# A change to a kernel

A Trainium2 kernel in raw Bass. Each change is traced through the code before it is run; then its result is given, and at the end why.

## The inputs

From the reference program:

~~~python
D_MODEL = 1024
BATCH = 1
SEQ = 256
DEPTH = 1
HEAD_DIM = D_MODEL // 16
N_FOX_HEADS = 8
N_MOBA_HEADS = 8
FOX_WIDTH = N_FOX_HEADS * HEAD_DIM
MOBA_WIDTH = N_MOBA_HEADS * HEAD_DIM
IN_COLS = 3 * FOX_WIDTH + N_FOX_HEADS + 3 * MOBA_WIDTH + 2 * D_MODEL
Q_BLOCK = 128
MOBA_BLOCK = 256
MOBA_TOPK = 3
MOBA_Q_CHUNK = 32
PEER_HEADS = 8
PEER_N_KEYS = 128
PEER_N_EXPERTS = PEER_N_KEYS * PEER_N_KEYS
PEER_TOPK = 16
PEER_QUERY_DIM = 256
PEER_HALF = PEER_QUERY_DIM // 2
PEER_TOKEN_CHUNK = 128
EPS = 1e-6
NEG = -1e30
kernel_name = "hybrid_fox_moba_peer_adaln_block"
_drawn_inputs = setup_inputs
def setup_inputs(seed: int = 0) -> dict:
    key = jax.random.key(seed)
    ks = jax.random.split(key, 20)
    D = D_MODEL
    nrm = lambda k, shape, s: jax.random.normal(k, shape, jnp.float32) * s
    return {
        "x": nrm(ks[0], (BATCH, SEQ, D), 1.0),
        "c": nrm(ks[1], (BATCH, D), 1.0),
        "w_ada": nrm(ks[2], (DEPTH, D, 6 * D), D ** -0.5),
        "b_ada": nrm(ks[3], (DEPTH, 6 * D), 0.02),
        "norm1_g": 1.0 + nrm(ks[4], (DEPTH, D), 0.05),
        "w_in": nrm(ks[5], (DEPTH, D, IN_COLS), D ** -0.5),
        "b_fgate": jnp.linspace(1.0, 4.0, N_FOX_HEADS, dtype=jnp.float32)[None, :] + nrm(ks[6], (DEPTH, N_FOX_HEADS), 0.1),
        "fox_q_g": 1.0 + nrm(ks[7], (DEPTH, HEAD_DIM), 0.05),
        "fox_k_g": 1.0 + nrm(ks[8], (DEPTH, HEAD_DIM), 0.05),
        "moba_q_g": 1.0 + nrm(ks[9], (DEPTH, HEAD_DIM), 0.05),
        "moba_k_g": 1.0 + nrm(ks[10], (DEPTH, HEAD_DIM), 0.05),
        "w_up_fox": nrm(ks[11], (DEPTH, FOX_WIDTH, D), FOX_WIDTH ** -0.5),
        "w_up_moba": nrm(ks[12], (DEPTH, MOBA_WIDTH, D), MOBA_WIDTH ** -0.5),
        "w_out": nrm(ks[13], (DEPTH, D, D), D ** -0.5),
        "norm2_g": 1.0 + nrm(ks[14], (DEPTH, D), 0.05),
        "w_peer_q": nrm(ks[15], (DEPTH, D, PEER_HEADS * PEER_QUERY_DIM), D ** -0.5),
        "peer_sub_keys": nrm(ks[16], (DEPTH, PEER_HEADS, 2, PEER_N_KEYS, PEER_HALF), PEER_HALF ** -0.5),
        "peer_u": nrm(ks[17], (DEPTH, PEER_N_EXPERTS, D), D ** -0.5),
        "peer_v": nrm(ks[18], (DEPTH, PEER_N_EXPERTS, D), (PEER_HEADS * PEER_TOPK) ** -0.5),
    }
def setup_inputs(seed=0):
    import zlib
    import numpy as np
    out = dict(_drawn_inputs(seed))
    spreads = {}
    factors = {'b_ada': 3.555,
     'norm1_g': 3.81,
     'fox_q_g': 8.0,
     'fox_k_g': 8.0,
     'moba_q_g': 8.0,
     'moba_k_g': 8.0,
     'norm2_g': 7.963}
    for name, (base, spread) in spreads.items():
        noise = np.random.default_rng([zlib.crc32(name.encode()), seed]).standard_normal(out[name].shape)
        drawn = base * np.exp(spread * noise) if base else spread * noise
        out[name] = jnp.asarray(drawn.astype(out[name].dtype))
    for name, factor in factors.items():
        out[name] = (out[name] * factor).astype(out[name].dtype)
    return out
~~~

## The kernel

This version passes the check below. Parts that the changes do not touch are left out, as marked.

~~~python
import math
from contextlib import ExitStack
import concourse.bass as bass
from concourse import mybir
F32 = mybir.dt.float32
F32R = mybir.dt.float32r
U32 = mybir.dt.uint32
I32 = mybir.dt.int32
ALU = mybir.AluOpType
ACT = mybir.ActivationFunctionType
AX_X = mybir.AxisListType.X
P = 128
EPS = 1e-6
NEG = -1e30
HD = 64
HEADS = 8
TOPK = 16
LISTS = 2 * HEADS
WIDE = 4
NARROW = 4
NCAND = WIDE * TOPK + (TOPK - WIDE) * NARROW
NW = 4
NHI = 6
NLO = 4
ND = 8
NB = 6
NS = 3
QA, VA, KA, QB, KB, VB = range(6)
QK = (QA, KA, QB, KB)
NZ_QKV = 6
LAG = 2
HEAD_PAIRS = HEADS // 2
LOW_ROW = 32
NZ = 10
NGATE = NZ - NZ_QKV
ADA = 12
ADA_FIRST = 4
ADA_PE = ((5, 6, 7), (5, 6, 7), (5, 6, 7), (3, 6, 7))
PLAIN = 4
MOD_ROW = (0, 2, 1, 4)
ADA_DURING = {QA: 4, KA: 5}
ITEMS = [(t, g, p) for t in range(2) for g in range(2) for p in range(HEAD_PAIRS)]
ALL_STEPS = len(ITEMS) + LAG + 1
ADA_LATE = {3: 6, 6: 7, 10: 8, 14: 9, 16: 10}
ADA_LAST = 11
ADA_LATE_FIRST = min(ADA_LATE.values())
ADA_STEP = (3, 3, 3, 3, 2, 2, 2, 2, 2, 2, 2, 2, 3, 3, 3, 3, 3, 3, 2)
GATE_STEP = (2, 2, 2, 2, 2, 3, 3, 2, 2, 1, 1, 2, 1, 1, 1, 2, 2, 1, 0)
PAIRS = TOPK // 2
OUT_WIDTH = (256, 512)
EARLY = 8
ROWS = 2 * HEADS * TOPK
SPLIT = 2
PARTED = 5
ALONE = 4
GROUPS = [[(0, 1), (1, 1), (2, 2), (4, 2), (6, 2)], [(0, 2), (2, 2), (4, 2), (6, 2)]]
SLOT = {
    "h2T1": 2,
    "queries": ((None, 1, 3, 5, 13, 16, 25, 28), (7, 10, 19, 22, 31, 34, 37, 40)),
    "keys": ((None, 2, 6, 18, 30), (42, 50, 58, 70)),
    "pairs": ((None, 2, 8, 20, 32), (44, 52, 60, 72)),
    "experts": ((None, 3, 10, 22, 34), (46, 54, 62, 74)),
}
NORM2_ROOT = 1
BUFFERS = [("R2a", 0), ("R2b", 0), ("R3a", 0), ("R3b", 0), ("G", 0), ("R0a", 0), ("R0b", 0), ("R1a", 0),
           ("R1b", 0), ("W", 12), ("X", 13), ("V", 52), ("S", 53), ("E", 76), ("Ka", 88), ("Kb", 89)]
def plan_buffers():
    order, waiting = [], list(BUFFERS)
    fills, last, table = {}, {}, []
    for n in range(ROWS):
        if n == PARTED:
            table.append(("parts", 0, None))
            continue
        while waiting and waiting[0][1] <= n:
            order.insert(0, waiting.pop(0)[0]) if n else order.append(waiting.pop(0)[0])
        name = order.pop(0)
        order.append(name)
        table.append((name, fills.get(name, 0), last.get(name)))
        fills[name] = fills.get(name, 0) + 1
        last[name] = n
    return table
def lay(behind, slot, stage):
    behind.setdefault(slot, []).append(stage)
def scored(t, m):
    if t == 0 and m < 2:
        return [m]
    return [m - 1, m] if m % 2 == 1 else []
def z_order(tiles):
    items = []
    behind = []
    for c in range(NZ_QKV):
        items += [("z", c, t) for t in range(tiles)]
        if c - 1 in ADA_DURING:
            items.append(("ada", ADA_DURING[c - 1]))
        if c == QA:
            items.append("f")
        if c == KB:
            items.append("Fcol")
    return items
def query_items(t, m):
    return [("qp", t, m)] + [("sc", t, m)] * (len(scored(t, m)) > 0)
def psum_plan(tiles):
    items = [("xT", t, h) for t in range(tiles) for h in range(2)]
# ... lines 104 to 121 left out
    for t in range(tiles):
        later += [(slot, 1, query_items(t, m)) for m, slot in enumerate(SLOT["queries"][t]) if slot is not None]
    for _, _, keys in sorted(later, key=lambda entry: entry[:2]):
        items += keys
    return {key: n for n, key in enumerate(items)}
def gate_blocks(u):
    return range(sum(GATE_STEP[:u]), sum(GATE_STEP[:u + 1]))
def block_kernel(nc, x, small, b_ada, b_fgate, norm2_g, ada_t, in_t, up_t, out_t, peer_t, keys_t, peer_uv, out):
    T, D = x.shape[1], x.shape[2]
    TILES = T // P
    KD = D // P
    HALF = D // 2
    NG = TILES * HEADS
    GW = HEADS * HD
# ... lines 136 to 138 left out
    assert sum(ADA_STEP) == (ADA - ADA_LATE_FIRST) * KD and len(ADA_STEP) == ALL_STEPS
    assert TILES == 2 and KD == 8 and GW == 512 and NG * TOPK == ROWS
    chunks = [("ada", n) for n in range(ADA_FIRST)]
    chunks += [("z", QA), ("z", VA), ("ada", 4), ("z", KA), ("ada", 5), ("z", QB), ("z", KB), ("z", VB)]
# ... lines 143 to 147 left out
    with ExitStack() as ctx:
        def sb(name, shape, dt=F32):
            return ctx.enter_context(nc.sbuf_tensor(name, shape, dt))
        def sem(name):
            return ctx.enter_context(nc.semaphore(name))
# ... lines 153 to 155 left out
        with ExitStack() as first:
            def sb_first(name, shape):
                return first.enter_context(nc.sbuf_tensor(name, shape, F32R))
# ... lines 159 to 197 left out
        wf = sm[:, 76:140].rearrange("p (k h) -> p k h", h=HEADS)
        group_no = {(t, n): n + t * len(GROUPS[0]) for t in range(TILES) for n in range(len(GROUPS[t]))}
        silu = sb("silu", [P, KD])
        mod = sb("mod", [P, 16])
# ... lines 202 to 220 left out
        i16 = sb("i16", [P, LISTS, TOPK], U32)
        tv = sb("tv", [P, 2, TOPK])
        pos = sb("pos", [P, 2 * TOPK], U32)
        gsum = sb("gsum", [P, 2, HEADS])
        g_sb = sb("g_sb", [P, NG * TOPK])
# ... lines 226 to 231 left out
        banks = [ctx.enter_context(nc.psum_tensor(f"bank{b}", [P, 512], F32)) for b in range(NB)]
        ps_y = ctx.enter_context(nc.psum_tensor("ps_y", [P, D], F32))
# ... lines 234 to 248 left out
        def uv_row(n):
            return places[table[n][0]]
        def u_row(n):
            return parted_u if n == PARTED else uv_row(n)[:, 0:D]
        def v_row(n):
            return parted_v if n == PARTED else uv_row(n)[:, D:2 * D]
        halves = peer_uv.rearrange("r (a d) -> (r a) d", d=D)
        def blocks_of(place):
            return place.rearrange("p (k n) -> p k n", n=512)
# ... lines 258 to 263 left out
        def peer_block(m, k):
            return next(run[:, k - first, :] for run, first in zip(peer_runs[m], peer_from[m]) if k < first + run.shape[1])
# ... lines 266 to 286 left out
        s_dve = sem("dve_step")
# ... lines 288 to 323 left out
        s_g0 = sem("top_scores_shifted")
        s_g1 = sem("top_scores_exp")
# ... lines 326 to 334 left out
        s_gelu = sem("gelu_ready")
        s_ew = sem("expert_weights_ready")
# ... lines 337 to 342 left out
        def bank(key):
            if key in turned_no:
                n = turned_no[key] % 2
                return ps_y[:, n * 512:(n + 1) * 512]
            return banks[plan[key] % NB]
        def await_item(eng, key):
            if key in turned_no:
                eng.wait_ge(s_turned, turned_no[key] + 1)
            else:
                eng.wait_ge(s_item, plan[key] + 1)
        def read(ins, key):
            return ins.then_inc(s_turned_read if key in turned_no else s_bank[plan[key] % NB], 1)
        def await_read(eng, key):
            if key in turned_no:
                eng.wait_ge(s_turned_read, turned_no[key] + 1)
            else:
                eng.wait_ge(s_bank[plan[key] % NB], plan[key] // NB + 1)
        def await_chunk_read(eng, n):
            what, m = chunks[n]
            if what == "ada" and m < ADA_FIRST:
                eng.wait_ge(s_summed, m + 1)
            elif what == "ada":
                eng.wait_ge(s_acc, m + 1)
            elif m == QA:
                await_item(eng, ("z", QA, TILES - 1))
            else:
                eng.wait_ge(s_w_lo, (m + 1) * KD - PLAIN)
        def await_block(eng, j):
            n, k = j // KD, j % KD
            if k < KD - 1:
                eng.wait_ge(s_w_used, n * (KD - 1) + k + 1 - PLAIN)
            elif n < NZ_QKV:
                await_item(eng, ("z", n, TILES - 1))
            else:
                eng.wait_ge(s_gate, (n - NZ_QKV + 1) * TILES)
# ... lines 378 to 390 left out
        def gates_done(u):
            return [n // KD * TILES + t for n in gate_blocks(u) if n % KD == KD - 1 for t in range(TILES)]
        block = ctx.enter_context(nc.Block())
        @block.sync
        def _(sp):
            def chunk(n):
                what, m = chunks[n]
                if n >= NW:
                    await_chunk_read(sp, n - NW)
                dst = ring[:, n % NW, :, :]
                src = {"ada": ada_t, "z": in_t, "up": up_t, "out": out_t}[what][m]
                sp.dma_start(dst, src).then_inc(s_chunk[n % NW], 16)
            def peer_run(m, r):
                first, last = peer_from[m][r:r + 2]
                sp.dma_start(peer_runs[m][r], peer_t[m, :, first:last, :]).then_inc(s_peer[m], 16)
# ... lines 406 to 413 left out
            for r, at in zip(MOD_ROW, (2, 3, 4, 5)):
                sp.dma_start(rows[0:1, r, :], b_ada[0:1, at * D:(at + 1) * D]).then_inc(s_bias, 16)
            for n in range(ADA_FIRST, len(chunks)):
                chunk(n)
# ... lines 418 to 507 left out
        def _(dve):
            steps = [0]
            def link(ins):
                steps[0] += 1
                ins.then_inc(s_dve, 1)
                dve.wait_ge(s_dve, steps[0])
            roots = [0]
            def inverse_root(n, count):
                v, r, q, m = (nrm[:, j, 0:count] for j in range(4))
                roots[0] += 1
                dve.tensor_scalar(v, ss[:, 0:count], 1.0 / n, EPS, ALU.mult, ALU.add).then_inc(s_var, 1)
                dve.wait_ge(s_root, roots[0])
                link(dve.reciprocal(r, q))
                link(dve.tensor_tensor(m, r, r, ALU.mult))
                link(dve.tensor_tensor(m, m, v, ALU.mult))
                link(dve.tensor_scalar(m, m, -0.5, 1.5, ALU.mult, ALU.add))
                link(dve.tensor_tensor(v, r, m, ALU.mult))
# ... lines 525 to 545 left out
            def low_parts(first, last):
                for j in range(first, min(last, NZ * KD)):
                    n, k = j // KD, j % KD
                    dve.wait_ge(s_w_hi, j + 1 - PLAIN)
                    if j >= PLAIN + NLO:
                        await_block(dve, j - NLO)
                    w = ring[:, chunk_no["z", n] % NW, k, :]
                    dve.tensor_tensor(w_lo[:, j % NLO, :], w, w_hi[:, j % NHI, :].bitcast(F32),
                                      ALU.subtract).then_inc(s_w_lo, 1)
            def partials_first(n):
                acc = sums_first[:, n % 2, :]
# ... lines 557 to 575 left out
            dve.wait_ge(s_silu, 1)
            dve.tensor_copy(pads[:, 0:KD, middle], silu[:].unsqueeze(2)).then_inc(s_silu, 1)
            for n in (0, 2):
                link(dve.tensor_scalar(gain[:, n:n + 1], gain[:, n:n + 1], -HD ** -0.5, None, ALU.mult))
# ... lines 580 to 601 left out
            def h_low():
                for n in range(KD // 2):
                    cut = slice(2 * n, 2 * n + 2)
                    dve.wait_ge(s_h_hi, n + 1)
                    dve.tensor_tensor(hT_lo[:, cut, :], hT[:, cut, :], hT_hi[:, cut, :].bitcast(F32),
                                      ALU.subtract).then_inc(s_h_lo, 1)
            xs, a, b = fx[0:HEADS, 0, :], fx[0:HEADS, 1, :], f_spare
            def forget_logits():
                dve.wait_ge(s_bf, 16)
                dve.wait_ge(s_zero_f, 2)
                await_item(dve, "f")
                read(dve.tensor_scalar(xs, bank("f")[0:HEADS, 0:T], bf[:, 0:1], None, ALU.add), "f")
                await_read(dve, "f")
                link(dve.scalar_tensor_tensor(out=a, in0=xs, scalar=-1.0, in1=xs, op0=ALU.mult, op1=ALU.min))
                dve.tensor_scalar(xs, xs, 0.0, None, ALU.min).then_inc(s_fneg, 1)
                dve.wait_ge(s_fneg, 1)
            def forget_plus_one():
                dve.wait_ge(s_fexp, 1)
                dve.tensor_scalar(b, b, 1.0, None, ALU.add).then_inc(s_fone, 1)
            def forget_sums():
                dve.wait_ge(s_fln, 1)
                link(dve.tensor_tensor(xs, xs, a, ALU.subtract))
                link(dve.memset(b, 1.0))
                dve.tensor_tensor_scan(a, b, xs, 0.0, ALU.mult, ALU.add).then_inc(s_F, 1)
                dve.wait_ge(s_F_hi, 1)
                dve.tensor_tensor(F_parts[LOW_ROW:LOW_ROW + HEADS, :], a, F_parts[0:HEADS, :].bitcast(F32),
                                  ALU.subtract).then_inc(s_F_lo, 1)
            z_seen = [0]
            def norm_piece(c_, piece):
# ... lines 631 to 675 left out
            def between(u):
                for n in (gate_blocks(u - 1) if u else ()):
                    j = NZ_QKV * KD + NLO + n
                    low_parts(j, j + 1)
                first = ADA_LATE_FIRST * KD + sum(ADA_STEP[:u])
                partials(first, first + ADA_STEP[u])
            def attention():
                for u in range(ALL_STEPS):
                    if u < len(ITEMS):
                        t, g, p = ITEMS[u]
                        nk = (t + 1) * P
                        key = ("S", t, g, p)
                        await_item(dve, key)
                        if u >= NS:
                            await_item(dve, ("PT",) + ITEMS[u - NS])
                        for j in range(2):
                            h = 2 * p + j
                            sl = score[:, u % NS, j, 0:nk]
                            logits = bank(key)[:, j * nk:(j + 1) * nk]
                            if g == 0:
                                ins = dve.scalar_tensor_tensor(out=sl, in0=logits, scalar=fcol[:, t, h:h + 1],
                                                               in1=mask[:, T - nk:T], op0=ALU.subtract, op1=ALU.add)
                            else:
                                ins = dve.scalar_tensor_tensor(out=sl, in0=dist[:, T - nk:T], scalar=slopes[h],
                                                               in1=logits, op0=ALU.mult, op1=ALU.add)
                        read(ins, key)
                        await_read(dve, key)
                        dve.tensor_reduce(mx[:, g, 2 * p:2 * p + 2], score[:, u % NS, :, 0:nk], AX_X,
                                          ALU.min).then_inc(s_sc_max, 1)
                    if 1 <= u <= len(ITEMS):
                        t, g, p = ITEMS[u - 1]
                        dve.wait_ge(s_exp, u)
                        dve.reciprocal(rsum[:, g, 2 * p:2 * p + 2], rsum[:, g, 2 * p:2 * p + 2]).then_inc(s_inv, 1)
                    between(u)
            def norm2_scale():
                for n in (8, 9):
                    await_read(dve, ("ada", n))
                dve.wait_ge(s_g2, 16)
                dve.scalar_tensor_tensor(out=rows[:, 1, :], in0=rows[:, 1, :], scalar=1.0, in1=g2_row,
                                         op0=ALU.add, op1=ALU.mult).then_inc(s_norm2_row, 1)
                dve.wait_ge(s_norm2_row, 1)
            def up(t, c_, g):
                key = ("up", t, c_, g)
                cut = wide[:, c_ * 512:(c_ + 1) * 512]
                to = tmp[:, 0, :] if g else cut
                await_item(dve, key)
                dve.wait_ge(s_sigmoid, 4 * t + 2 * c_ + g + 1)
                if t and g == 0:
                    await_item(dve, ("mixT", t - 1, c_))
                read(dve.tensor_tensor(to, gates[:, t, 2 * g + c_, :], bank(key)[:], ALU.mult), key)
                await_read(dve, key)
                if g:
                    dve.tensor_tensor(cut, cut, to, ALU.add).then_inc(s_xn, 1)
                    dve.wait_ge(s_xn, TILES + t * 2 + c_ + 1)
            def out_part(t, q):
                key = ("o", t, q)
                width = OUT_WIDTH[t]
                cut = slice(q * width, (q + 1) * width)
                product = tmp[:, q % 2, 0:width]
                await_item(dve, key)
                dve.wait_ge(s_x, 32)
                read(dve.tensor_tensor(product, bank(key)[:, 0:width], rows[:, 0, cut], ALU.mult), key)
                await_read(dve, key)
                dve.tensor_tensor(x_sb[:, t, cut], x_sb[:, t, cut], product, ALU.add).then_inc(s_x1, 1)
                dve.wait_ge(s_x1, t * 4 + q + 1)
                link(dve.tensor_tensor(h2[:, t, cut], x_sb[:, t, cut], rows[:, 1, cut], ALU.mult))
            def norm2(t):
                parts = D // OUT_WIDTH[t]
                dve.wait_ge(s_sq4, t * 4 + parts)
                link(dve.tensor_reduce(ss[:, 0:1], sq4[:, 0:parts], AX_X, ALU.add))
                inverse_root(D, 1)
                for h in range(2):
                    cut = slice(h * HALF, (h + 1) * HALF)
                    dve.scalar_tensor_tensor(out=h2[:, t, cut], in0=h2[:, t, cut], scalar=nrm[:, 0, 0:1],
                                             in1=rows[:, 2, cut], op0=ALU.mult, op1=ALU.add).then_inc(s_h2, 1)
                dve.wait_ge(s_h2, 2 * t + 2)
            def top16(values, indices, scores, n, found=0):
                for half in range(2):
                    cut = slice(8 * half, 8 * half + 8)
                    if half >= found:
                        for l in range(n):
                            ins = dve.max(values(l)[:, cut], scores(l))
                        link(ins)
                        for l in range(n):
                            ins = dve.max_index(indices(l)[:, cut], values(l)[:, cut], scores(l))
                        link(ins)
                    if half == 0:
                        for l in range(n):
                            ins = dve.match_replace(scores(l), values(l)[:, cut], scores(l), -3.0e38)
                        link(ins)
            def choose_first():
# ... lines 767 to 779 left out
                link(dve.tensor_tensor(sums8.rearrange("p (a b) -> p a b", b=EARLY),
                                       v16[:, 0, 0:EARLY].unsqueeze(2).to_broadcast([P, EARLY, EARLY]),
                                       v16[:, 1, 0:EARLY].unsqueeze(1).to_broadcast([P, EARLY, EARLY]), ALU.add))
                link(dve.max(tv[:, 0, 0:EARLY], sums8))
                link(dve.max_index(pos[:, 0:EARLY], tv[:, 0, 0:EARLY], sums8))
                link(dve.tensor_scalar(pw[:, 0:EARLY], pos[:, 0:EARLY], 3, None, ALU.logical_shift_right))
                link(dve.tensor_scalar(pw[:, EARLY:2 * EARLY], pos[:, 0:EARLY], EARLY - 1, None, ALU.bitwise_and))
                place = tmp[:, 1, 0:2 * EARLY * EARLY]
                oh = place.rearrange("p (q k r) -> p q k r", q=2, k=EARLY)
                oh2 = place.rearrange("p (k r) -> p k r", r=EARLY)
                link(dve.tensor_tensor(oh2, pw[:, 0:2 * EARLY].unsqueeze(2).to_broadcast([P, 2 * EARLY, EARLY]),
                                       iota_f[:, 0:EARLY].unsqueeze(1).to_broadcast([P, 2 * EARLY, EARLY]), ALU.is_equal))
                link(dve.tensor_tensor(oh, oh, i16f[:, 0:2, 0:EARLY].unsqueeze(2).to_broadcast([P, 2, EARLY, EARLY]),
                                       ALU.mult))
                link(dve.tensor_reduce(pf[:, 0:2 * EARLY], oh2, AX_X, ALU.add))
                dve.scalar_tensor_tensor(out=eid[:, 1:EARLY], in0=pf[:, 1:EARLY], scalar=float(P),
                                         in1=pf[:, EARLY + 1:2 * EARLY], op0=ALU.mult, op1=ALU.add).then_inc(s_eid, 1)
# ... lines 797 to 799 left out
                                      ALU.mult, ALU.add).then_inc(s_parted_id, 1)
            def choose_keys(t, n):
                h, nh = GROUPS[t][n]
                await_read(dve, ("sc", t, h + nh - 1))
                top16(lambda l: v16[:, 2 * h + l, :], lambda l: i16[:, 2 * h + l, :],
                      lambda l: sc[:, (2 * h + l) * P:(2 * h + l + 1) * P], 2 * nh, found=int(t == n == 0))
            def choose_pairs(t, n):
                h, nh = GROUPS[t][n]
                lists = slice(2 * h, 2 * (h + nh))
                s1 = v16[:, lists, :].rearrange("p (h q) k -> p h q k", q=2)
                link(dve.tensor_copy(i16f[:, 0:2 * nh, :], i16[:, lists, :]))
                cd = cand[:, 0:nh, :]
                c1 = cd[:, :, 0:WIDE * TOPK].rearrange("p h (a b) -> p h a b", b=TOPK)
                c2 = cd[:, :, WIDE * TOPK:NCAND].rearrange("p h (a b) -> p h a b", b=NARROW)
                link(dve.tensor_tensor(c1, s1[:, :, 0, 0:WIDE].unsqueeze(3).to_broadcast([P, nh, WIDE, TOPK]),
                                       s1[:, :, 1, :].unsqueeze(2).to_broadcast([P, nh, WIDE, TOPK]), ALU.add))
                link(dve.tensor_tensor(
                    c2, s1[:, :, 0, WIDE:TOPK].unsqueeze(3).to_broadcast([P, nh, TOPK - WIDE, NARROW]),
                    s1[:, :, 1, 0:NARROW].unsqueeze(2).to_broadcast([P, nh, TOPK - WIDE, NARROW]), ALU.add))
                p3 = pos[:, 0:nh * TOPK].rearrange("p (h k) -> p h k", k=TOPK)
                top16(lambda l: tv[:, l, :], lambda l: p3[:, l, :], lambda l: cd[:, l, :], nh)
            def choose_experts(t, n):
                h, nh = GROUPS[t][n]
                nk = nh * TOPK
                tp = tv[:, 0:nh, :]
                at = t * P + h * TOPK
                gt = g_sb[:, at:at + nk].rearrange("p (h k) -> p h k", k=TOPK)
                dve.tensor_tensor(gt, tp, tp[:, :, 0:1].to_broadcast([P, nh, TOPK]),
                                  ALU.subtract).then_inc(s_g0, 1)
                ps = pos[:, 0:nk]
                x, code, ranks = pw[:, 0:nk], pw[:, 2 * TOPK:2 * TOPK + nk], pw[:, 4 * TOPK:4 * TOPK + 2 * nk]
                link(dve.tensor_scalar(x, ps, float(WIDE * TOPK), 0.0, ALU.subtract, ALU.max))
                link(dve.tensor_scalar(x, x, 4 * TOPK - NARROW, None, ALU.bitwise_and))
                link(dve.scalar_tensor_tensor(out=code, in0=x, scalar=float(TOPK // NARROW - 1), in1=ps,
                                              op0=ALU.mult, op1=ALU.add))
                link(dve.tensor_scalar(ranks[:, 0:nk], code, 4, None, ALU.logical_shift_right))
                link(dve.tensor_scalar(ranks[:, nk:2 * nk], code, TOPK - 1, None, ALU.bitwise_and))
                ii = i16f[:, 0:2 * nh, :].rearrange("p (h q) k -> p h q k", q=2)
                place = tmp[:].rearrange("p a n -> p (a n)")[:, 0:2 * nk * TOPK]
                oh = place.rearrange("p (q h k r) -> p q h k r", q=2, h=nh, k=TOPK)
                oh2 = place.rearrange("p (k r) -> p k r", r=TOPK)
                link(dve.tensor_tensor(oh2, ranks.unsqueeze(2).to_broadcast([P, 2 * nk, TOPK]),
                                       iota_f[:].unsqueeze(1).to_broadcast([P, 2 * nk, TOPK]), ALU.is_equal))
                for q in range(2):
                    ins = dve.tensor_tensor(oh[:, q], oh[:, q], ii[:, :, q, :].unsqueeze(2).to_broadcast([P, nh, TOPK, TOPK]),
                                            ALU.mult)
                link(ins)
                link(dve.tensor_reduce(pf[:, 0:2 * nk], oh2, AX_X, ALU.add))
                m, d = pf[:, 0:nk], pf[:, nk:2 * nk]
                new = slice(EARLY if t == n == 0 else 0, nk)
                dve.scalar_tensor_tensor(out=eid[:, at:at + nk][:, new], in0=m[:, new], scalar=float(P), in1=d[:, new],
                                         op0=ALU.mult, op1=ALU.add).then_inc(s_eid, nh)
                dve.wait_ge(s_g1, group_no[t, n] + 1)
                link(dve.tensor_reduce(gsum[:, 0, 0:nh], gt, AX_X, ALU.add))
                link(dve.reciprocal(gsum[:, 1, 0:nh], gsum[:, 0, 0:nh]))
                link(dve.tensor_tensor(gt, gt, gsum[:, 1, 0:nh].unsqueeze(2).to_broadcast([P, nh, TOPK]), ALU.mult))
            behind = {}
            for t in range(TILES):
                for n in range(0 if t else 1, len(GROUPS[t])):
                    lay(behind, SLOT["keys"][t][n], lambda t=t, n=n: choose_keys(t, n))
                    lay(behind, SLOT["pairs"][t][n], lambda t=t, n=n: choose_pairs(t, n))
                    lay(behind, SLOT["experts"][t][n], lambda t=t, n=n: choose_experts(t, n))
            def part_ids():
                dve.wait_ge(s_eid, NG + 1)
                for part in range(2):
                    dve.tensor_scalar(late_id[:, part, :], eid[:, ROWS - SPLIT:ROWS], 2.0, float(part),
                                      ALU.mult, ALU.add).then_inc(s_late_id, 1)
            lay(behind, SLOT["experts"][TILES - 1][-1], part_ids)
            first_behind = {}
            def run(slot):
                for stage in behind.get(slot, ()):
                    stage()
            def dots(pair):
                for n in (2 * pair, 2 * pair + 1):
                    if n == PARTED:
                        dve.wait_ge(s_parted_u, 16)
                    else:
                        dve.wait_ge(s_uv[table[n][0]], 16 * (table[n][1] + 1))
                    at = n % (2 * TOPK)
                    dve.tensor_tensor_reduce(u_row(n), u_row(n), h2[:, n // P, :], 1.0, 0.0,
                                             ALU.mult, ALU.add, adot[:, at:at + 1]).then_inc(s_dot, 1)
            def finish(t):
                for h in range(2):
                    if h == 0:
                        dve.wait_ge(s_half, t + 1)
                    else:
                        dve.wait_ge(s_added, (t + 1) * HEADS * TOPK)
                    cut = slice(h * HALF, (h + 1) * HALF)
                    dve.tensor_tensor(tmp[:, h, :], ps_y[:, cut], rows[:, 4, cut], ALU.mult).then_inc(s_ytaken, 1)
                    dve.wait_ge(s_ytaken, 2 * t + h + 1)
                    dve.tensor_tensor(x_sb[:, t, cut], x_sb[:, t, cut], tmp[:, h, :], ALU.add).then_inc(s_yrow, 1)
                dve.wait_ge(s_yrow, 2 * t + 2)
            attention()
            await_item(dve, ("ada", ADA - 1))
            for c_ in range(2):
                for g in range(2):
                    up(0, c_, g)
            norm2_scale()
            for n in range(4):
                out_part(0, n)
            norm2(0)
            up(1, 0, 0)
            choose_first()
            up(1, 1, 0)
            for c_ in range(2):
                up(1, c_, 1)
            choose_keys(0, 0)
            choose_pairs(0, 0)
            choose_experts(0, 0)
            for half in range(2):
                lay(first_behind, half, lambda half=half: out_part(1, half))
            lay(first_behind, 1, lambda: norm2(1))
            lay(behind, HEADS * PAIRS, lambda: finish(0))
            for pair in range(NG * PAIRS):
                dots(pair)
                for stage in first_behind.get(pair, ()):
                    stage()
                run(pair)
            finish(1)
        @block.scalar
        def _(act):
            rooted = [0]
            def root(count):
                rooted[0] += 1
                act.wait_ge(s_var, rooted[0])
                act.activation(nrm[:, 2, 0:count], nrm[:, 0, 0:count], ACT.Sqrt).then_inc(s_root, 1)
            act.dma_start(bf[:], b_fgate.rearrange("a h -> h a")).then_inc(s_bf, 16)
            act.wait_ge(s_small, 16)
            act.activation(silu[:], cols[:, 0:KD], ACT.Sigmoid).then_inc(s_sig, 1)
            act.wait_ge(s_pool, 1)
            act.activation(root_of_one[:], ones[:, 0:1], ACT.Sqrt).then_inc(s_warm, 1)
            act.wait_ge(s_x, 16)
            for t in range(TILES):
                squared = gates[:, 1, 2 * t:2 * t + 2, :].rearrange("p a n -> p (a n)")
                act.activation(squared, x_sb[:, t, :], ACT.Square, accum_out=ss[:, t:t + 1]).then_inc(s_sq, 1)
            root(TILES)
            act.wait_ge(s_zero_f, 2)
            act.activation(kz[:].rearrange("p g a j t -> p (g a j) t"),
                           fx[:, 0, :].unsqueeze(1).to_broadcast([P, 4 * HEAD_PAIRS, T]), ACT.Copy).then_inc(s_zero_k, 1)
            act.wait_ge(s_summed, ADA_FIRST)
            act.activation(mod_rows, ps_y[0:ADA_FIRST, 0:512], ACT.Copy).then_inc(s_mod_rows, 1)
# ... lines 941 to 949 left out
            def h_high():
                await_read(act, ("xT", 0, 1))
                await_read(act, ("xT", 1, 1))
                for n in range(KD // 2):
                    cut = slice(2 * n, 2 * n + 2)
                    act.activation(hT_hi[:, cut, :], hT[:, cut, :], ACT.Copy).then_inc(s_h_hi, 1)
            def round_weights(first, last):
                for j in range(first, min(last, NZ * KD)):
                    n, k = j // KD, j % KD
                    no = chunk_no["z", n]
                    if k == 0 or j == PLAIN:
                        act.wait_ge(s_chunk[no % NW], 16 * (no // NW + 1))
                    if j >= PLAIN + NHI:
                        await_block(act, j - NHI)
                    act.activation(w_hi[:, j % NHI, :], ring[:, no % NW, k, :], ACT.Copy).then_inc(s_w_hi, 1)
            def forget_exp():
                act.wait_ge(s_fneg, 1)
                act.activation(f_spare, fx[0:HEADS, 1, :], ACT.Exp).then_inc(s_fexp, 1)
            def forget_log():
                act.wait_ge(s_fone, 1)
                act.activation(fx[0:HEADS, 1, :], f_spare, ACT.Ln).then_inc(s_fln, 1)
            def forget_high():
                act.wait_ge(s_F, 1)
                act.activation(F_parts[0:HEADS, :], fx[0:HEADS, 1, :], ACT.Copy).then_inc(s_F_hi, 1)
# ... lines 974 to 990 left out
            def row_out(n):
                key = ("ada", n)
                await_item(act, key)
                r, h = MOD_ROW[(n - ADA_FIRST) // 2], n % 2
                read(act.activation(rows[:, r, h * HALF:(h + 1) * HALF], bank(key)[:], ACT.Copy), key)
# ... lines 996 to 1027 left out
            def between(u):
                for m in gates_done(u):
                    act.wait_ge(s_gate, m + 1)
                    act.activation(gates[:, m % TILES, m // TILES, :], ps_y[:, (m % 2) * 512:(m % 2 + 1) * 512],
                                   ACT.Copy).then_inc(s_gz, 1)
                for n in gate_blocks(u):
                    j = NZ_QKV * KD + NHI + n
                    round_weights(j, j + 1)
                if u in ADA_LATE:
                    row_out(ADA_LATE[u])
            def sigmoids(t):
                act.wait_ge(s_gz, 4 * TILES)
                for c_ in range(2):
                    for g in range(2):
                        z = gates[:, t, 2 * g + c_, :]
                        act.activation(z, z, ACT.Sigmoid).then_inc(s_sigmoid, 1)
# ... lines 1044 to 1077 left out
            def to_tT(t, name, h):
                key = (name, t, h)
                await_item(act, key)
                read(act.activation(tT[:, t, 4 * h:4 * h + 4, :],
                                    bank(key)[:].rearrange("p (a n) -> p a n", n=P), ACT.Copy), key)
            def squares(t, n):
                act.wait_ge(s_x1, 4 * t + n + 1)
                if t:
                    act.wait_ge(s_h2, 2)
                    act.wait_ge(s_sq4, 4 + n)
                cut = slice(n * OUT_WIDTH[t], (n + 1) * OUT_WIDTH[t])
                squared = diag[:, 4:8, :] if t else diag[:, 2 * n:2 * n + 2, :]
                act.activation(squared.rearrange("p a n -> p (a n)"), x_sb[:, t, cut], ACT.Square,
                               accum_out=sq4[:, n:n + 1]).then_inc(s_sq4, 1)
            def warm_root():
                act.activation(root_of_one[:], ones[:, 0:1], ACT.Sqrt).then_inc(s_warm, 1)
# ... lines 1094 to 1110 left out
            def choice(t, n):
                act.wait_ge(s_g0, group_no[t, n] + 1)
                h, nh = GROUPS[t][n]
                gt = g_sb[:, t * P + h * TOPK:t * P + (h + nh) * TOPK]
                act.activation(gt, gt, ACT.Exp).then_inc(s_g1, 1)
            gelus = [0]
            def weights_of(rows_):
# ... lines 1118 to 1120 left out
                act.wait_ge(s_dot, first + count)
                act.activation(gel[:, some], adot[:, at:at + count], ACT.Gelu_apprx_tanh).then_inc(s_gelu, 1)
                gelus[0] += 1
                act.wait_ge(s_gelu, gelus[0])
# ... lines 1125 to 1128 left out
                for n in rows_:
# ... lines 1130 to 1133 left out
                    act.activation(diag[:, n % ND, :], ident[:], ACT.Copy,
                                   scale=ew[:, c_:c_ + 1]).then_inc(s_diag, 1)
            def expert_weights(pair):
                if pair >= NG * PAIRS - ALONE:
                    for n in (2 * pair, 2 * pair + 1):
                        weights_of((n,))
                else:
                    weights_of((2 * pair, 2 * pair + 1))
# ... lines 1142 to 1155 left out
            def run(slot):
                for stage in behind.get(slot, ()):
                    stage()
# ... lines 1159 to 1178 left out
        def _(pe):
            def fill(key):
                n = plan[key]
                if n >= NB:
                    pe.wait_ge(s_bank[n % NB], n // NB)
                return banks[n % NB]
            def done(ins):
                return ins.then_inc(s_item, 1)
            def chunk(key):
                n = chunk_no[key]
                pe.wait_ge(s_chunk[n % NW], 16 * (n // NW + 1))
                return ring[:, n % NW, :, :]
            def turn(key, srcs):
                b = fill(key)
                for j, src in enumerate(srcs):
                    ins = pe.transpose(b[:, j * P:(j + 1) * P], src, ident[:])
                done(ins)
            def ada_row(n):
                pe.wait_ge(s_acc, n + 1)
                done(pe.matmul(fill(("ada", n))[:], ones[:], sums[:, n % 2, :], start=True, stop=True))
            def ada_first(n):
                to = ps_y[0:ADA_FIRST, 0:512]
                mine = slice(ADA_FIRST - 1 - n, 2 * ADA_FIRST - 1 - n)
                pe.wait_ge(s_ada_half if n == ADA_FIRST - 1 else s_chunk[n], 16)
                for k in ADA_PE[n]:
                    if n == ADA_FIRST - 1 and k >= KD // 2:
                        pe.wait_ge(s_chunk[n], 16)
                    pe.matmul(to, pads[:, k, mine], ring[:, n, k, :], start=(n == 0 and k == ADA_PE[0][0]), stop=False)
                pe.wait_ge(s_acc, n + 1)
                pe.matmul(to, pads[:, KD, mine], sums_first[:, n % 2, :], start=False,
                          stop=(n == ADA_FIRST - 1)).then_inc(s_summed, 1)
# ... lines 1210 to 1223 left out
            def h_ready(t, k):
                if k % 4 == 3:
                    await_read(pe, ("xT", t, k // 4))
                else:
                    pe.wait_ge((s_h, s_h1)[t], k // 4 * 3 + k % 4 + 1)
# ... lines 1229 to 1243 left out
            def turn_qk(c_):
                for t in range(TILES):
                    key = ("qkT", c_, t)
                    await_read(pe, ("z", c_, t))
                    n = turned_no[key]
                    if n >= 2:
                        pe.wait_ge(s_turned_read, n - 1)
                    for j in range(4):
                        ins = pe.transpose(bank(key)[:, j * P:(j + 1) * P], qn[:, n % 2, j * P:(j + 1) * P], ident[:])
                    ins.then_inc(s_turned, 1)
# ... lines 1254 to 1283 left out
            def gate_block(n):
                j = NZ_QKV * KD + n
                if n == 0:
                    pe.wait_ge(s_turned_read, len(turned_no))
                elif n % KD == 0:
                    pe.wait_ge(s_gz, n // KD * TILES)
                fast_block(j, [ps_y[:, t * 512:(t + 1) * 512] for t in range(TILES)], s_gate)
            def between(u):
                if u in ADA_LATE:
                    ada_row(ADA_LATE[u])
                for j in gate_blocks(u):
                    gate_block(j)
            pe.wait_ge(s_const, 5)
            pe.wait_ge(s_zero_k, 1)
            def attention():
                for u in range(ALL_STEPS):
                    if u < len(ITEMS):
                        t, g, p = ITEMS[u]
                        nk = (t + 1) * P
                        if t == 0 and p == 0:
                            for n in range(TILES):
# ... lines 1305 to 1309 left out
                        b = fill(("S", t, g, p))
                        ins = pe.matmul(b[:, 0:2 * nk].rearrange("p (j n) -> p j n", j=2), qT[:, g, p, t * P:(t + 1) * P],
                                        kz[:, g, p, :, 0:nk], start=True, stop=(g == 1))
                        if g == 0:
                            for j in range(2):
                                ins = pe.matmul(b[:, j * nk:(j + 1) * nk], sel[:, 2 * p + j, :], F_parts[:, 0:nk],
                                                start=False, stop=(j == 1))
                        done(ins)
                    if 0 <= u - LAG < len(ITEMS):
# ... lines 1319 to 1322 left out
                        for m in range(t + 1):
                            for j in range(2):
                                at = (2 * m + j) * P
                                ins = pe.transpose(b[:, at:at + P], score[:, i % NS, j, m * P:(m + 1) * P], ident[:])
                        done(ins)
                    if 0 <= u - LAG - 1 < len(ITEMS):
# ... lines 1329 to 1338 left out
            def turn_wide(t, h):
                pe.wait_ge(s_xn, TILES + 2 * t + h + 1)
                turn(("mixT", t, h), [wide[:, (4 * h + j) * P:(4 * h + j + 1) * P] for j in range(4)])
            def up(t, c_, g, first=0, last=4):
                await_read(pe, ("y", t, 0, 3))
                await_read(pe, ("y", t, 1, 3))
                w = chunk(("up", g)).rearrange("p (k a) n -> p k (a n)", a=2)
                key = ("up", t, c_, g)
                b = bank(key) if first else fill(key)
                for k in range(first, last):
                    ins = pe.matmul(b[:], yT[:, t, g, k, :], w[:, k, c_ * 512:(c_ + 1) * 512],
                                    start=(k == 0), stop=(k == 3))
                if last == 4:
                    done(ins)
            def out_part(t, q, halves=(0, 1)):
                width = OUT_WIDTH[t]
                w = chunk(("out", q * width // 512))
                at = q * width % 512
                key = ("o", t, q)
                for half in halves:
                    b = bank(key) if half else fill(key)
                    await_read(pe, ("mixT", t, half))
                    for k in range(4 * half, 4 * half + 4):
                        ins = pe.matmul(b[:, 0:width], tT[:, t, k, :], w[:, k, at:at + width],
                                        start=(k == 0), stop=(k == KD - 1))
                if 1 in halves:
                    done(ins)
            def turn_h2(t):
                for h in range(2):
                    pe.wait_ge(s_h2, 2 * t + h + 1)
                    turn(("h2T", t, h), [h2[:, t, (4 * h + j) * P:(4 * h + j + 1) * P] for j in range(4)])
            def queries(t, m):
                pe.wait_ge(s_peer[m // 2], 16 * len(peer_runs[m // 2]))
                b = fill(("qp", t, m))
                for j in range(2):
                    at = m % 2 * 256 + j * P
                    for k in range(KD):
                        if k % 4 == 0:
                            await_read(pe, ("h2T", t, k // 4))
                        ins = pe.matmul(b[:, j * P:(j + 1) * P], peer_block(m // 2, k)[:, at:at + P], tT[:, t, k, :],
                                        start=(k == 0), stop=(k == KD - 1))
                done(ins)
# ... lines 1381 to 1392 left out
            for t in range(TILES):
                for m, slot in enumerate(SLOT["queries"][t]):
                    if slot is not None:
                        lay(behind, slot, lambda t=t, m=m: queries(t, m))
            def add_rows(pair):
                for n in (2 * pair, 2 * pair + 1):
                    first, last = n % P == 0, n % P == P - 1
                    pe.wait_ge(s_diag, n + 1)
                    if n == PARTED:
                        pe.wait_ge(s_parted_v, 16)
                    if n >= ROWS - SPLIT:
                        pe.wait_ge(s_late_v[n - ROWS + SPLIT], 16)
                    for h in range(2):
                        cut = slice(h * HALF, (h + 1) * HALF)
                        ins = pe.matmul(ps_y[:, cut], diag[:, n % ND, :], v_row(n)[:, cut], start=first, stop=last)
                        if h == 0 and last:
                            ins.then_inc(s_half, 1)
                    ins.then_inc(s_added, 1)
            attention()
            ada_row(ADA_LAST)
            for n in range(4):
                up(0, n // 2, n % 2)
            turn_wide(0, 0)
            for n in range(2):
                out_part(0, n, (0,))
            turn_wide(0, 1)
            for n in range(2, 4):
                out_part(0, n, (0,))
            for n in range(4):
                out_part(0, n, (1,))
            up(1, 0, 0)
            up(1, 1, 0, last=1)
            turn_h2(0)
            queries(0, 0)
            up(1, 1, 0, first=1)
            for c_ in range(2):
                up(1, c_, 1)
            for h in range(2):
                turn_wide(1, h)
            for n in range(2):
                out_part(1, n)
            for pair in range(NG * PAIRS):
                for stage in behind.get(pair, ()):
                    stage()
                if pair == HEADS * PAIRS:
                    pe.wait_ge(s_ytaken, 2)
                add_rows(pair)
_INS = ["x", "small", "b_ada", "b_fgate", "norm2_g", "ada_t", "in_t", "up_t", "out_t", "peer_t", "keys_t", "peer_uv"]
def kernel(**inputs):
    import numpy as np
    import concourse.bacc as bacc
    from concourse.bass_utils import run_bass_kernel_spmd
    nc = bacc.Bacc("TRN2", target_bir_lowering=False, num_devices=1)
    arrays, args = {}, []
    a = inputs
    def columns(v):
        return v.reshape(-1, 128).T
    def tiled(w, width):
        return w.reshape(w.shape[0] // 128, 128, w.shape[1] // width, width).transpose(2, 1, 0, 3)
    w_in = a["w_in"][0]
    f_at = 3 * 512
    at = [0, 1024, 512] + [f_at + 8 + n * 512 for n in range(7)]
    w_z = np.concatenate([w_in[:, c:c + 512] for c in at], axis=1)
    w_f = w_in[:, f_at:f_at + 8].reshape(8, 128, 8).transpose(1, 0, 2).reshape(128, 64)
    gains = np.stack([np.tile(a[name][0], 2) for name in ("fox_q_g", "fox_k_g", "moba_q_g", "moba_k_g")], axis=1)
# ... lines 1458 to 1472 left out
    for name in _INS:
        v = np.ascontiguousarray(data[name])
        arrays[f"in_{name}"] = v
        args.append(nc.dram_tensor(f"in_{name}", v.shape, mybir.dt.from_np(v.dtype), kind="ExternalInput").ap())
    out = nc.dram_tensor("out_y", inputs["x"].shape, F32, kind="ExternalOutput").ap()
    block_kernel(nc, *args, out)
    r = run_bass_kernel_spmd(nc, [arrays], core_ids=[0])
    return r.results[0]["out_y"]
~~~

## The check

Each version is built for the chip and then run in the instruction-level simulator with its race detector on. The run must end, and the outputs must be finite and agree with the reference within bounds. A version can fail by a data race, a semaphore race, a deadlock, NaN or inf, wrong values, a read of memory that it has not written, or a refusal by the build. The simulator fills memory that was never written with NaN and refuses most reads of bytes that still belong to an earlier tile.

## Change 1, to the kernel above

~~~diff
--- before.py
+++ after.py
@@ -62,8 +62,8 @@
     "experts": ((None, 3, 10, 22, 34), (46, 54, 62, 74)),
 }
 NORM2_ROOT = 1
-BUFFERS = [("R2a", 0), ("R2b", 0), ("R3a", 0), ("R3b", 0), ("G", 0), ("R0a", 0), ("R0b", 0), ("R1a", 0),
-           ("R1b", 0), ("W", 12), ("X", 13), ("V", 52), ("S", 53), ("E", 76), ("Ka", 88), ("Kb", 89)]
+BUFFERS = [("R2a", 0), ("R2b", 0), ("R3a", 0), ("R3b", 0), ("G", 0), ("R0a", 0), ("R0b", 0), ("R1a", 10),
+           ("R1b", 11), ("W", 12), ("X", 13), ("V", 52), ("S", 53), ("E", 76), ("Ka", 88), ("Kb", 89)]
 def plan_buffers():
     order, waiting = [], list(BUFFERS)
     fills, last, table = {}, {}, []
@@ -818,14 +818,27 @@
                     s1[:, :, 1, 0:NARROW].unsqueeze(2).to_broadcast([P, nh, TOPK - WIDE, NARROW]), ALU.add))
                 p3 = pos[:, 0:nh * TOPK].rearrange("p (h k) -> p h k", k=TOPK)
                 top16(lambda l: tv[:, l, :], lambda l: p3[:, l, :], lambda l: cd[:, l, :], nh)
+            def gates_of(t, n):
+                h, nh = GROUPS[t][n]
+                at = t * P + h * TOPK
+                return nh, g_sb[:, at:at + nh * TOPK].rearrange("p (h k) -> p h k", k=TOPK)
+            def shift_best(t, n):
+                nh, gt = gates_of(t, n)
+                tp = tv[:, 0:nh, :]
+                dve.tensor_tensor(gt, tp, tp[:, :, 0:1].to_broadcast([P, nh, TOPK]),
+                                  ALU.subtract).then_inc(s_g0, 1)
+            def scale_gates(t, n):
+                nh, gt = gates_of(t, n)
+                dve.wait_ge(s_g1, group_no[t, n] + 1)
+                link(dve.tensor_reduce(gsum[:, 0, 0:nh], gt, AX_X, ALU.add))
+                link(dve.reciprocal(gsum[:, 1, 0:nh], gsum[:, 0, 0:nh]))
+                link(dve.tensor_tensor(gt, gt, gsum[:, 1, 0:nh].unsqueeze(2).to_broadcast([P, nh, TOPK]), ALU.mult))
             def choose_experts(t, n):
                 h, nh = GROUPS[t][n]
                 nk = nh * TOPK
-                tp = tv[:, 0:nh, :]
                 at = t * P + h * TOPK
-                gt = g_sb[:, at:at + nk].rearrange("p (h k) -> p h k", k=TOPK)
-                dve.tensor_tensor(gt, tp, tp[:, :, 0:1].to_broadcast([P, nh, TOPK]),
-                                  ALU.subtract).then_inc(s_g0, 1)
+                if not t == n == 0:
+                    shift_best(t, n)
                 ps = pos[:, 0:nk]
                 x, code, ranks = pw[:, 0:nk], pw[:, 2 * TOPK:2 * TOPK + nk], pw[:, 4 * TOPK:4 * TOPK + 2 * nk]
                 link(dve.tensor_scalar(x, ps, float(WIDE * TOPK), 0.0, ALU.subtract, ALU.max))
@@ -849,10 +862,8 @@
                 new = slice(EARLY if t == n == 0 else 0, nk)
                 dve.scalar_tensor_tensor(out=eid[:, at:at + nk][:, new], in0=m[:, new], scalar=float(P), in1=d[:, new],
                                          op0=ALU.mult, op1=ALU.add).then_inc(s_eid, nh)
-                dve.wait_ge(s_g1, group_no[t, n] + 1)
-                link(dve.tensor_reduce(gsum[:, 0, 0:nh], gt, AX_X, ALU.add))
-                link(dve.reciprocal(gsum[:, 1, 0:nh], gsum[:, 0, 0:nh]))
-                link(dve.tensor_tensor(gt, gt, gsum[:, 1, 0:nh].unsqueeze(2).to_broadcast([P, nh, TOPK]), ALU.mult))
+                if not t == n == 0:
+                    scale_gates(t, n)
             behind = {}
             for t in range(TILES):
                 for n in range(0 if t else 1, len(GROUPS[t])):
@@ -869,8 +880,8 @@
             def run(slot):
                 for stage in behind.get(slot, ()):
                     stage()
-            def dots(pair):
-                for n in (2 * pair, 2 * pair + 1):
+            def dots(pair, which=(0, 1)):
+                for n in (2 * pair + a for a in which):
                     if n == PARTED:
                         dve.wait_ge(s_parted_u, 16)
                     else:
@@ -905,13 +916,18 @@
                 up(1, c_, 1)
             choose_keys(0, 0)
             choose_pairs(0, 0)
+            shift_best(0, 0)
+            dots(0, (0,))
+            scale_gates(0, 0)
+            dots(0, (1,))
             choose_experts(0, 0)
             for half in range(2):
                 lay(first_behind, half, lambda half=half: out_part(1, half))
             lay(first_behind, 1, lambda: norm2(1))
             lay(behind, HEADS * PAIRS, lambda: finish(0))
             for pair in range(NG * PAIRS):
-                dots(pair)
+                if pair:
+                    dots(pair)
                 for stage in first_behind.get(pair, ()):
                     stage()
                 run(pair)
@@ -1429,9 +1445,10 @@
                 up(1, c_, 1)
             for h in range(2):
                 turn_wide(1, h)
-            for n in range(2):
-                out_part(1, n)
-            for pair in range(NG * PAIRS):
+            out_part(1, 0)
+            add_rows(0)
+            out_part(1, 1)
+            for pair in range(1, NG * PAIRS):
                 for stage in behind.get(pair, ()):
                     stage()
                 if pair == HEADS * PAIRS:
~~~

### Trace

1. The hunks in order.
 a. `BUFFERS`: R1a and R1b move from first row 0 to rows 10 and 11. This alters `table`, and so the place, fill count and previous row of some expert rows.
 b. `choose_experts` is split: `gates_of`, `shift_best` (reads `tv`, writes `g_sb`, increments `s_g0`) and `scale_gates` (waits `s_g1`, uses `gsum`, `g_sb`).
 c. The end of `choose_experts` calls `scale_gates` except for t = n = 0.
 d. `dots` takes `which`.
 e. The DVE main order becomes shift, dot 0, scale, dot 1, `choose_experts(0, 0)`; the loop skips `dots(0)`.
 f. PE order becomes `out_part(1, 0)`, `add_rows(0)`, `out_part(1, 1)`, then the loop from pair 1.

2. Hunk a by hand. At n = 0, `waiting[0][1] <= 0` appends R2a, R2b, R3a, R3b, G, R0a, R0b. Rows 0 to 4 take R2a, R2b, R3a, R3b, G. Row 5 is `PARTED` and takes no place. Rows 6 and 7 take R0a and R0b. Row 8 takes R2a with (fill 1, last 0), row 9 takes R2b with (1, 1). At n = 10 R1a goes to the front and is used; row 11 takes R1b, row 12 W, row 13 X, row 14 R3a with last 2. The list stays sorted by first row, so nothing waits behind a later entry, and the entries from W on keep their rows. Before, rows 8 and 9 were R1a and R1b.

3. Does anything overwrite row 0 too early? Row 8 refills R2a. Its issuing lines on the Pool queue, with `await_first_use`, are left out; the table still hands them the previous row 0, whose last reader is `add_rows(0)`, and that ends each row with `ins.then_inc(s_added, 1)`. PE now reaches that increment before `out_part(1, 1)`, so the refill has its release early. The first uses of R1a and R1b come two rows later, which can only relax the pressure on their old contents. The count in `dots`, `16 * (table[n][1] + 1)`, is 32 for row 8, from the same table, and 16 for row 10. DVE's wait for 16 on R2a precedes dot 0, which precedes the release of row 0, so the second fill cannot satisfy the first wait.

4. Hunk b: are the values of `tv` the same at `shift_best(0, 0)`? `choose_pairs(0, 0)` ends with `top16`, whose last operation is linked: it increments `s_dve` and DVE waits. `shift_best` follows at once and reads `tv[:, 0:1, :]`. For (0, 0), h = 0, nh = 1, at = 0, so `gt` is `g_sb[:, 0:16]` in both versions. The next write of `tv` is `choose_pairs(0, 1)` in slot 2, after `scale_gates` has waited on ACT's exp, which itself waited on `s_g0`. The bytes are safe.

5. Is the count of `s_g0` and `s_g1` kept? Group (0, 0) has `group_no` 0. The direct calls run once, and `if not t == n == 0` (true unless both are zero) stops a second increment. The groups (0, 1), (0, 2), (0, 3) and then (1, 0) on still run both halves inside `choose_experts`, in the same order. For (1, 0), t = 1 and n = 0: `t == n` is false, so both halves run. Increments and waits remain one to a group.

6. Hunk d and e: operands of the early dots. Row 0 needs R2a filled (`s_uv >= 16`), row 1 R2b. Their ids come from `choose_first`, run earlier (partly left out; it prints `eid[:, 1:EARLY]`, with EARLY = 8), and not from `choose_experts(0, 0)`, whose `new` starts at 8. `h2[:, 0, :]` was finished by `norm2(0)`, which ends with `dve.wait_ge(s_h2, 2 * t + 2)`, value 2. `adot` columns 0 and 1 are new columns. `which` as (0,) and (1,) gives n = 0 and n = 1, so `s_dot` counts 1, 2 in row order, and `dots(1)` goes on to 3, 4. No dot is done twice, since the loop tests `if pair`.

7. Can ACT read gates before they are normalised? `expert_weights(0)` calls `weights_of((0, 1))`, because pair 0 is below 128 - 4. That waits `s_dot` for `first + count`, which is 2 for rows 0 and 1. The second increment comes from dot 1, issued after `scale_gates`, whose three operations are each linked with a DVE wait. So `s_dot` at 2 implies the scaled `g_sb` has landed. Had both dots been before the scale, the order would be gone; the split `dots(0, (0,))` / `dots(0, (1,))` preserves it. The lines of `weights_of` that read `g_sb` are left out, but no print shows another signal being needed.

8. Neighbours on DVE. `scale_gates` reads `gt` written by ACT, guarded by `s_g1`. Dot 1 touches R2b, `h2`, `adot`; `choose_experts` touches `pos`, `pw`, `i16f`, `tmp`, `pf`, `eid`. These are disjoint. The last operation of `choose_experts(0, 0)` now reads `pf` with only `s_eid` after it, where formerly linked gate work followed. Who next writes `pf`? `choose_experts(0, 1)` in slot 3, after many DVE instructions with waits on later DVE completions (`await_read` and `s_x1` in `out_part(1, 0)` first). The Trainium skill describes the Vector queue as strict FIFO, so those waits cover the earlier read. `out_part(1, 0)` writes `tmp[:, 0, 0:512]`, and the last read of `place` in `tmp` is the linked `tensor_reduce` into `pf`. The consumers of the `eid` columns that `choose_experts(0, 0)` writes wait on `s_eid`.

9. Hunk f: PSUM. `add_rows(0)` opens `ps_y` with `start=first` at n = 0 in both halves, then row 1 accumulates. `out_part(1, 1)` now runs between rows 1 and 2. Does its `start` clear the bits of `ps_y`? The Trainium skill says that a first matmul clears only the bank it writes, and `fill(("o", 1, 1))` returns one of `banks[0..5]`, not `ps_y`. The last earlier readers of `ps_y`, ACT's gate copies, were awaited by `act.wait_ge(s_gz, 4 * TILES)` in `sigmoids`, and `s_diag` comes from ACT later. `add_rows` takes no number in `plan`, so the order of the plan's items, ("o", 1, 0) then ("o", 1, 1), is unchanged.

10. Does the skipped slot 0 lose PE work? The printed slots for PE are `h2T1` at 2 and queries from 1 up, with `None` for the one issued directly. No printed stage sits at 0. Lines 1381 to 1392 are left out.

11. Deadlock question: PE now needs `s_diag >= 2` before `out_part(1, 1)`. The chain is ACT diag 0 and 1, from `s_dot` 2, from DVE. DVE before that point needs `up(1, *)`, the first keys and `s_g1`; all PE parts of those are issued before `out_part(1, 0)`. `choose_experts(0, 0)` has no wait on PE. After it, DVE waits for ("o", 1, 0), already issued, then `dots(1)`, then ("o", 1, 1), which PE gives once diag 0 and 1 exist.

12. The other side of that chain is ACT: `squares(1, 1)` waits `s_x1 >= 6`, which now depends on `add_rows(0)`. If it stood before `expert_weights(0)` a cycle would close. ACT's main order, lines 1159 to 1178, is left out. The printed `squares` for t = 1 uses `diag[:, 4:8, :]`, slots of rows 4 to 7, which leaves diag 0 to 3 to pairs 0 and 1. DVE's slots 0 and 1 for `out_part(1, half)` and `NORM2_ROOT = 1` fit an ACT that serves pair 0 before the second square. Nothing printed closes a cycle.

13. Weighing. Counts, places and PSUM banks agree. The riskiest new access is ACT's use of `g_sb` for rows 0 and 1; it is closed by `dots(0, (1,))` after the linked `scale_gates(0, 0)`. The remaining doubt is the order of ACT's unseen program against PE's earlier `add_rows(0)`, where a hang would be the form of failure. The forecast is a pass.

Verdict before the run: it passes the check (chance of passing: 86 in 100).

### Result

The version passed the check. It also gave the right result on a Trainium2 chip.

## Why change 1 passed

A near version failed with a data race:

~~~text
RaceCondition: Single-core race (core 0)
WRITE(g_sb) without proper synchronization with prior op READ(g_sb) which is Activation instruction #281, but this WRITE is only synchronized with Activation instructions through #279.
Prior Instruction I-3732 : ACT Activation wait:S[gelu_ready]>=1 out=[dt.float32@mask_set+48:[[256, 128], [1, 1]]] in=[dt.float32@g_sb_set:[[256, 128], [1, 1]], 0, dt.float32@mask_set+32:[[256, 128], [1, 1]], 0] func=ActivationFunctionType.Copy  update:S[expert_weights_ready]++1
[cut]
~~~

From that version to this one:

~~~diff
--- before.py
+++ after.py
@@ -840,6 +840,4 @@
                 if not t == n == 0:
                     shift_best(t, n)
-                else:
-                    scale_gates(t, n)
                 ps = pos[:, 0:nk]
                 x, code, ranks = pw[:, 0:nk], pw[:, 2 * TOPK:2 * TOPK + nk], pw[:, 4 * TOPK:4 * TOPK + 2 * nk]
@@ -883,6 +881,6 @@
                 for stage in behind.get(slot, ()):
                     stage()
-            def dots(pair):
-                for n in (2 * pair, 2 * pair + 1):
+            def dots(pair, which=(0, 1)):
+                for n in (2 * pair + a for a in which):
                     if n == PARTED:
                         dve.wait_ge(s_parted_u, 16)
@@ -920,5 +918,7 @@
             choose_pairs(0, 0)
             shift_best(0, 0)
-            dots(0)
+            dots(0, (0,))
+            scale_gates(0, 0)
+            dots(0, (1,))
             choose_experts(0, 0)
             for half in range(2):
~~~

The weak point is the softmax weight of rows 0 and 1. DVE now issues their dots around the scaling of `g_sb[:, 0:16]`, and ACT reads that tensor when it turns a dot into an expert weight. What keeps it right is `scale_gates(0, 0)` standing before `dots(0, (1,))`. ACT's `weights_of((0, 1))` begins with `act.wait_ge(s_dot, first + count)`, which for this pair is 2, and the second increment comes from dot 1. The three operations of `scale_gates` are each followed by DVE's wait on `s_dve`, so the scaled gates have landed when `s_dot` reaches 2.

The near version ran `dots(0)` whole, and `choose_experts(0, 0)` then called `scale_gates(0, 0)`. `s_dot` reached 2 first. The message names an ACT Copy that waits `gelu_ready>=1`, reads one column of `g_sb` and updates `expert_weights_ready`: the first pair's weight. The unordered WRITE of `g_sb` is likely the final multiply in `scale_gates`; DVE was synchronised with ACT only through #279, likely the exp behind `s_g1`, not #281.

The rule comes from the message and the code: a rewrite and another engine's read of the same bytes need a semaphore between them.

The trace in hindsight. Step 7 decided it: it names the split of the two dots as what preserves the order, and says that both dots before the scale would lose it. That is the near version's fault.

Step 5 is false in its list: "The groups (0, 1), (0, 2), (0, 3) and then (1, 0)". `GROUPS[0]` has five entries, so (0, 4) comes before (1, 0); the one-increment-per-group finding stands.

Steps 3, 6, 7, 10 and 12 rested partly on left-out lines. The pass settles for this run the doubt of step 12, that ACT's unseen order might close a cycle with `add_rows(0)`.

To carry over. When a consumer's signal is moved ahead of an in-place rewrite, find which increment releases the consumer on the other engine and check that the rewrite has completed before that increment is issued.
